# A change to a kernel

A Trainium2 kernel in raw Bass. Each change is traced through the code before it is run; then its result is given, and at the end why.

## The inputs

From the reference program:

~~~python
D_MODEL = 1024
BATCH = 1
SEQ = 512
DEPTH = 2
DEC_BATCH = 8
DEC_SEQ = 1
PAST_LEN = 1024
PAGE_SIZE = 128
HEAD_DIM = 64
ROT_DIM = HEAD_DIM // 4
ROPE_THETA = 500000.0
NSA_HEADS = 8
NSA_GROUPS = 2
NSA_HPG = NSA_HEADS // NSA_GROUPS
CMP_STRIDE = 16
CMP_BLOCK = 2 * CMP_STRIDE
SEL_BLOCK = 64
TOP_N = 16
WINDOW = 512
SB_HEADS = 4
FOX_HEADS = 4
FORGET_BIAS_INIT = 3.0
Q_BLOCK = 128
NSA_W = NSA_HEADS * HEAD_DIM
NSA_KV_W = NSA_GROUPS * HEAD_DIM
SB_W = SB_HEADS * HEAD_DIM
FOX_W = FOX_HEADS * HEAD_DIM
N_IN = NSA_W + 6 * NSA_KV_W + 3 * NSA_HEADS + 3 * SB_W + 3 * FOX_W + FOX_HEADS + 3 * D_MODEL
D_FF = ((8 * D_MODEL + 3 * 256 - 1) // (3 * 256)) * 256
SEL_FORCE_SCORE = 1.0e4
NEG_INF = -1.0e30
RMS_EPS = 1e-6
kernel_name = 'nsa_stickbreak_fox_hybrid_step'
~~~

The reference program's inputs, by name, type and shape:

~~~text
x_prompt: float32 [1, 512, 1024]
x_sample: float32 [8, 1, 1024]
cache_nsa_cmp_kv: float32 [2, 80, 128, 2, 2, 64]
cache_nsa_sel_kv: float32 [2, 80, 128, 2, 2, 64]
cache_sb_kv: float32 [2, 80, 128, 2, 4, 64]
cache_fox_kv: float32 [2, 80, 128, 2, 4, 64]
cache_fox_logf: float32 [2, 80, 128, 4]
state_nsa_win_kv: float32 [2, 8, 512, 2, 2, 64]
page_table: int32 [8, 8]
norm_mix_g: float32 [2, 1024]
norm_ffn_g: float32 [2, 1024]
norm_final_g: float32 [1024]
w_in: float32 [2, 1024, 5916]
b_forget: float32 [2, 4]
cmp_pos: float32 [2, 32, 64]
w_cmp_k: float32 [2, 2048, 64]
w_cmp_v: float32 [2, 2048, 64]
w_up_nsa: float32 [2, 512, 1024]
w_up_sb: float32 [2, 256, 1024]
w_up_fox: float32 [2, 256, 1024]
w_out: float32 [2, 1024, 1024]
w_ffn_gate: float32 [2, 1024, 2816]
w_ffn_up: float32 [2, 1024, 2816]
w_ffn_down: float32 [2, 2816, 1024]
~~~

## The kernel

This version passes the check below. Parts that the changes do not touch are left out, as marked.

~~~python
import concourse.bass as bass
from concourse import mybir
from contextlib import ExitStack
import numpy as np
P = 128
D = 1024
KD = D // P
SEQ, NS = 512, 8
T = SEQ + NS
H2 = T // 2
TT = SEQ // P
DEPTH = 2
PAST, PAGE = 1024, 128
NPG = PAST // PAGE
# ... lines 15 to 22 left out
DFF = 2816
NF = DFF // P
# ... lines 25 to 29 left out
NT = 22
# ... lines 31 to 45 left out
CHUNKS = ([("in", c) for c in range(6)] + [("cmp", 0)]
          + [x for h in range(2) for x in [("up", h)] + [("mg", h, b) for b in range(3)]]
          + [("out", 0), ("out", 1)] + [("ffn", j) for j in range(NF // 2)]
# ... lines 49 to 57 left out
USLOTS = 6
NKU = UNITS.index(("selv", 0, 0))
# ... lines 60 to 66 left out
_fx = TURNS.index((("fxk", 0, 0), 0))
# ... lines 68 to 71 left out
BEHIND = CHUNKS.index(("mg", 0, 0))
CMPT = 4 * NS
def in_order():
    dec = [("sc", 0), ("sc", 1), ("sc", 2)]
    last = {u[0]: n for n, (u, j) in enumerate(TURNS) if u[0][0] != "p"}
# ... lines 77 to 100 left out
    cutoff = parts.index(("turn", 41, 0))
# ... lines 102 to 116 left out
def w_dmas(ch):
    return {"cmp": 2, "up": 4, "ffn": 2}.get(ch[0], {("in", 0): 8, ("in", 2): 2}.get(ch, 1))
def u_dmas(u):
    return {"cmp": 4, "selk": 8, "selv": 8, "wink": 1, "winv": 1}.get(u[0], 4)
def layer_counts():
    items = len(ITEMS)
    ksteps = CMPT + len(TURNS)
    c = dict(sq_ready=2 * KD, sq_used=2 * KD, rs_ready=2, h_ready=2 * KD, x_upd=2 * KD,
             proj_ps=NT, proj_ev=NT, rot_ps=len(ROPE), rope_done=len(ROPE), nat_ps=len(NAT), nat_ev=len(NAT),
             new_ps=1, new_ev=1, gate_ps=1, gate_ev=1, gate_sig=1, lf_abs=1, lf_ln=1, lf_done=1, cum_ps=1, cum_ev=1,
             sig_dma=32, lf_in=16 * NS * NPG, out_dma=16 * (len(NAT) + len(STORED) + 2), q_ev=1, new_ready=1,
             kc_own=2, ck_ev=1, cvt_ps=1, cvt_ev=1,
             kt_ps=ksteps, kt_ev=ksteps, kt_ea=CMPT, cs_ps=16, cs_ev=8, cvs_ps=2, cvs_ev=2,
             s_ps=items, nm_ready=items, exp_done=items, rr_ready=items, p_scaled=items, pt_ps=2 * items,
             pt_ev_a=items, pt_ev_d=items, pv_done=2 * len(SOFT), o_ev=8,
             sbz_ps=4, sb_ln=4, sb_sp=4, sbc_ps=4, sb_w=4, sb_pv=4,
             smm=sum(KSTEPS[u[0]] for u in UNITS[:NKU] if u[0] in ("selk", "wink", "fxk", "sbk")),
# ... lines 134 to 140 stand in the diff
    ALU, ACT, AX = mybir.AluOpType, mybir.ActivationFunctionType, mybir.AxisListType
    PER = layer_counts()
    ctx = ExitStack()
    with ctx:
        def sb(name, shape, dt=f32):
            return ctx.enter_context(nc.sbuf_tensor(name, shape, dt))
        xT = sb("xT", [P, KD, T])
        hT = sb("hT", [P, KD, T])
        PT = sb("PT", [P, NT, T])
# ... lines 150 to 152 left out
        units = sb("units", [P, USLOTS, 1024])
# ... lines 154 to 183 left out
        s1 = sb("s1", [64, 32])
# ... lines 185 to 189 left out
        ps = ctx.enter_context(nc.psum_tensor("ps", [P, 8, 512], f32))
        def ar(at, *shape):
            n = int(np.prod(shape))
            v = arena[:, at:at + n]
            if len(shape) == 1:
                return v
            names = "abcd"[:len(shape)]
            return v.rearrange(f"p ({' '.join(names)}) -> p {' '.join(names)}", **dict(zip(names, shape)))
        posn = ar(5120, DEPTH, P)[0:STRIDE]
        sq, rs, rinv = ar(0, 2, T), ar(2 * T, T), ar(3 * T, T)
        ropet, knat, natS = ar(0, T), ar(T, len(NATV) + 2, TT * P), ar(T + 7 * 512 + 512, len(NAT), P)
        KC = arena[:, 0:4 * 8 * 162].rearrange("p (v g m n) -> p v g m n", v=2, g=G, m=8)
        W_OWN, W_POS = 2 * PAST // STRIDE, (2 * PAST + SEQ) // STRIDE
        cvT = ar(5184, 2, NCS)
# ... lines 204 to 207 left out
        SS, PTs, SW, PTw = ar(0, 1025), ar(1028, NPG, 64), ar(1544, 513), ar(2060, 4, 64)
        SF, PTf = ar(2320, 1025), ar(3348, NPG, 32)
        za, zsp, zw = ar(3604, 256), ar(3860, 256), ar(4116, NPG, 32)
        acc = ar(0, 256)
        ZS = arena[64:96, 0:1024]
        LFP = ar(4880, 512)[0:NS * NPG]
        KT = ar(5396, 2, 512)
        sg = [vnat[:, :, :, :].rearrange("p a b c -> p (a b c)")[:, i * T:(i + 1) * T] for i in range(2)]
# ... lines 216 to 222 stand in the diff
        identb, mcausal, mstrict, mcmpb = (maskb[:, i * P:(i + 1) * P] for i in range(4))
        ident, rot = C("ident"), C("rot")
        o0 = CONST["upper"][0]
        cum_fwd = cst[:, o0:o0 + 4 * P]
        o1 = CONST["ones"][0]
        cum_bwd = cst[:, o1:o1 + 8 * P]
        sems = {}
# ... lines 230 to 234 left out
        CREDIT = {name: PER[name] for name in ("down_ps", "v_sel", "v_fox", "v_sb")}
# ... lines 236 to 249 left out
        def at(eng, name, l, n):
            assert n >= 1, name
            return count(eng, l, PER[name], n + CREDIT.get(name, 0) + BASE.get(name, 0))
        def apart(eng):
            value = regs[eng.engine]["value"]
            eng.reg_add(value, value, 1)
            eng.reg_mul(value, value, 2)
        chunk_read, up, mg, ou = {}, 0, 0, 0
        for n, ch in enumerate(CHUNKS):
            k = ch[0]
# ... lines 260 to 266 stand in the diff
        for n, ch in enumerate(CHUNKS):
            cnt[n % RING] += 16 * w_dmas(ch)
            w_at.append(cnt[n % RING])
        w_per = cnt
        u_at, cnt, last_in = [], [0] * USLOTS, {}
        for n, u in enumerate(UNITS):
            cnt[n % USLOTS] += 16 * u_dmas(u)
# ... lines 274 to 284 left out
        def weights_in(eng, l, ch):
            n = CHUNKS.index(ch)
            eng.wait_ge(sems[f"w{n % RING}"], count(eng, l, w_per[n % RING], w_at[n]))
            return ring[:, n % RING, :]
        def unit_in(eng, l, u):
            n = UNITS.index(u)
            eng.wait_ge(sems[f"u{n % USLOTS}"], count(eng, l, u_per[n % USLOTS], u_at[n]))
            return units[:, n % USLOTS, :]
        def half(ap):
            return ap.rearrange("p (h t) -> p h t", h=2)
        def pair(b):
            return ps[:, b:b + 2, 0:H2]
        block = ctx.enter_context(nc.Block())
        @block.sync
        def _(sp):
            dma = sp.dma_start
            dma(cst[:, :], A["consts"][:, 0:NKEEP]).then_inc(sems["const_in"], 16)
            dma(hT[:, :, :].rearrange("p a b -> p (a b)")[:, 0:NCONST - NKEEP], A["consts"][:, NKEEP:NCONST]).then_inc(sems["const_in"], 16)
            dma(ar(0, TT, D), A["x_prompt"][0].rearrange("(t p) d -> p t d", p=P)).then_inc(sems["const_in"], 16)
            dma(ar(TT * D, D)[0:NS], A["x_sample"].rearrange("b s d -> (b s) d")).then_inc(sems["const_in"], 16)
# ... lines 305 to 313 left out
            def load_chunk(l, n):
                ch = CHUNKS[n]
# ... lines 316 to 323 left out
                if ch == ("in", 0):
# ... lines 325 to 328 left out
                elif ch == ("in", 2):
# ... lines 330 to 332 left out
                elif ch[0] == "in":
                    c0 = (0, 512, 1024, 1304, 1816, 2328)[ch[1]]
                    put(0, KD, 512, w_in[:, :, c0:c0 + 512])
                elif ch[0] == "cmp":
                    for j, w in enumerate(("w_cmp_k", "w_cmp_v")):
                        put(1024 * j, STRIDE, DH, A[w][l].rearrange("(m p) e -> p m e", p=P))
                elif ch[0] == "mg":
                    c0 = 2844 + ch[2] * D + ch[1] * 512
                    put(0, KD, 512, w_in[:, :, c0:c0 + 512])
                elif ch[0] == "up":
                    cs = slice(ch[1] * 512, ch[1] * 512 + 512)
# ... lines 344 to 351 left out
                elif ch[0] == "out":
# ... lines 353 to 361 left out
            def load_unit(l, n):
# ... lines 363 to 365 left out
                slot, sem = units[:, n % USLOTS, :], sems[f"u{n % USLOTS}"]
# ... lines 367 to 383 left out
                if kind == "fxk" and h == 1:
                    first = page(b * NPG)
# ... lines 386 to 395 left out
                else:
# ... lines 397 to 402 left out
                    first = page(b * NPG + h * k)
# ... lines 404 to 427 left out
        def _(pe):
# ... lines 429 to 431 left out
            pe.sem_inc(sems["down_ps"], PER["down_ps"])
# ... lines 433 to 435 left out
            for k in range(KD):
# ... lines 437 to 440 left out
                tp(ps[:, 2 * (k % 2) + 1, 0:NS], ar(TT * D, D)[0:NS, k * P:(k + 1) * P], NS).then_inc(sems["xt_ps"], 1)
# ... lines 442 to 444 left out
            def norm(l, w):
                pe.wait_ge(sems["x_upd"], count(pe, l, PER["x_upd"], w * KD + KD - 2))
                for k in range(KD):
                    pe.wait_ge(sems["sq_ready"], at(pe, "sq_ready", l, w * KD + k + 1))
                    mm(ps[:, 0, 0:H2], C("ones")[:, 0:P], sq[:, k % 2, 0:H2], start=k == 0, stop=k == KD - 1)
                    mm(ps[:, 1, 0:H2], C("ones")[:, 0:P], sq[:, k % 2, H2:T], start=k == 0, stop=k == KD - 1).then_inc(sems["sq_used"], 1)
            def tile(b, pairs, before=lambda k: None):
                n = len(pairs)
                for k, (w, a) in enumerate(pairs):
                    before(k)
                    mm(ps[:, b, 0:H2], w, a[:, 0:H2], start=k == 0, stop=k == n - 1)
                    last = mm(ps[:, b + 1, 0:H2], w, a[:, H2:T], start=k == 0, stop=k == n - 1)
                return last
            def project(l):
                def post(i):
                    pe.wait_ge(sems["proj_ev"], at(pe, "proj_ev", l, i + 1))
                    if i in ROPE:
# ... lines 462 to 467 left out
                        mm(ps[:, 5, 0:H2], rot, PT[:, i, H2:T], start=True, stop=True).then_inc(sems["rot_ps"], 1)
                def nat(i):
# ... lines 470 to 472 left out
                    if i in ROPE:
                        pe.wait_ge(sems["rope_done"], at(pe, "rope_done", l, ROPE.index(i) + 1))
# ... lines 475 to 479 left out
                for i in range(NT):
# ... lines 481 to 485 left out
                    for k in range(KD):
                        if i == 0:
                            pe.wait_ge(sems["h_ready"], at(pe, "h_ready", l, k + 1))
# ... lines 489 to 491 left out
                    if i == WINV:
                        pe.wait_ge(sems["rope_done"], at(pe, "rope_done", l, ROPE.index(WINK)))
# ... lines 494 to 670 left out
            def turn_s(l, n):
# ... lines 672 to 682 left out
                bank = ps[:, 4, :]
# ... lines 684 to 752 left out
            def zs(l, part):
# ... lines 754 to 759 left out
                elif part == 2:
                    pe.wait_ge(sems["z_sp"], at(pe, "z_sp", l, 1))
                    mm(ps[:, 5, 0:256], C("nupper"), zsp[:, :], start=True, stop=True, skip_group_check=True)
                    for k in range(1, NPG):
                        last = mm(ps[:, 5, 0:(NPG - k) * 32], C("nones"), zsp[:, k * 32:256], start=False, stop=True, skip_group_check=True)
                    last.then_inc(sems["zc_ps"], 1)
            def value_s(l, b, h):
                sk = dict(stop=True, skip_group_check=True)
# ... lines 768 to 781 left out
                bank = ps[:, 4 + 3 * (b % 2), :]
# ... lines 783 to 785 left out
                for j in range(4):
                    fox = mm(bank[64:96, 0:256], PTf[:, 4 * h + j, :], sf[:, j, :], start=h == 0 and j == 0, **sk)
                    stick = mm(bank[96:128, 0:256], zw[:, 4 * h + j, :], sb_[:, j, :], start=h == 0 and j == 0, **sk)
                    for i in range(each * j, each * (j + 1)):
                        sel = mm(bank[0:64, 0:P], pn[:, i, :], sn[:, i, :], start=h == 0 and i == 0, **sk)
# ... lines 791 to 793 left out
            def attend(l):
# ... lines 795 to 803 left out
                apart(pe)
                sk = dict(start=False, stop=True, skip_group_check=True)
# ... lines 806 to 812 left out
            def merge(l):
# ... lines 814 to 816 left out
                for hf in range(2):
                    w = weights_in(pe, l, ("up", hf))
                    for br in range(3):
                        k0 = (0, 4, 6)[br]
                        for c in range(4):
                            if n >= 4:
                                pe.wait_ge(sems["mt_ev"], at(pe, "mt_ev", l, n - 3))
                            tile(2 * (n % 4), [(w[:, (k0 + k) * 512 + c * P:(k0 + k) * 512 + (c + 1) * P], PT[:, t, :]) for k, t in enumerate(OT[br])]
                                 ).then_inc(sems["mt_ps"], 1)
                            n += 1
                    for br in range(3):
                        w = weights_in(pe, l, ("mg", hf, br)).rearrange("p (k n) -> p k n", k=KD)
                        for c in range(4):
                            pe.wait_ge(sems["mt_ev"], at(pe, "mt_ev", l, n - 3))
                            tile(2 * (n % 4), [(w[:, k, c * P:(c + 1) * P], hT[:, k, :]) for k in range(KD)]).then_inc(sems["mt_ps"], 1)
                            n += 1
                for hf in range(2):
                    w = weights_in(pe, l, ("out", hf)).rearrange("p (k n) -> p k n", k=KD)
                    for c in range(4):
                        if n < 52:
                            pe.wait_ge(sems["mt_ev"], at(pe, "mt_ev", l, n - 3))
                        else:
                            pe.wait_ge(sems["x_upd"], at(pe, "x_upd", l, n - 51))
                        if hf == 0 and c == 0:
                            pe.wait_ge(sems["u_ready"], at(pe, "u_ready", l, 8))
# ... lines 842 to 858 stand in the diff
                    for h in range(2):
                        w = weights_in(pe, l, ("down", n, h))[:, 0:NF // 2 * 256].rearrange("p (k n) -> p k n", k=NF // 2)
                        for k in range(NF // 2):
                            for c in range(2):
                                for t in range(2):
                                    last = mm(ps[:, 4 * (n % 2) + 2 * c + t, 0:H2], w[:, k, c * P:(c + 1) * P], PT[:, h * (NF // 2) + k, t * H2:(t + 1) * H2],
                                              start=h == 0 and k == 0, stop=h == 1 and k == NF // 2 - 1)
                        last.then_inc(sems["down_ps"], 1)
            with pe.Fori(0, DEPTH) as i:
# ... lines 868 to 874 left out
                ffn(l)
            norm(DEPTH, 0)
            for k in range(KD):
                pe.wait_ge(sems["h_ready"], at(pe, "h_ready", DEPTH, k + 1))
                if k >= 2:
                    pe.wait_ge(sems["y_ev"], k - 1)
                for t in range(TT):
                    tp(ps[:, 4 + 2 * (k % 2), t * P:(t + 1) * P], hT[:, k, t * P:(t + 1) * P], P)
                tp(ps[0:NS, 5 + 2 * (k % 2), 0:P], hT[:, k, SEQ:T], P).then_inc(sems["y_ps"], 1)
        @block.scalar
        def _(act):
            fn = nc.scalar.activation
            act.wait_ge(sems["const_ok"], 1)
            act.wait_ge(sems["init_z"], 2)
            def norm(l, w):
                for k in range(KD):
# ... lines 891 to 893 left out
                    fn(sq[:, k % 2, :], xT[:, k, :], ACT.Square).then_inc(sems["sq_ready"], 1)
                act.wait_ge(sems["sq_used"], at(act, "sq_used", l, (w + 1) * KD))
                fn(half(rs), pair(0), ACT.Sqrt, bias=epsb[:, 0:1], scale=1.0 / D).then_inc(sems["rs_ready"], 1)
            def project(l):
# ... lines 898 to 901 left out
                def store(n):
                    t = NAT[n]
                    act.wait_ge(sems["nat_ev"], at(act, "nat_ev", l, n + 1))
                    src = vnat[:, NATV.index(t), :, :] if t in NATV else rows(knat[:, NATK.index(t), :])
# ... lines 906 to 914 left out
                def gates():
                    act.wait_ge(sems["gate_ev"], at(act, "gate_ev", l, 1))
                    fn(gnat[:, :, 0:24], gnat[:, :, 0:24], ACT.Sigmoid)
                    fn(gsmp[:, 0:24], gsmp[:, 0:24], ACT.Sigmoid).then_inc(sems["gate_sig"], 1)
                    fn(lft[:, :, :], lfn[:, :, :], ACT.Abs)
                    fn(lfst[:, :], lfs[:, :], ACT.Abs).then_inc(sems["lf_abs"], 1)
                    act.wait_ge(sems["lf_abs"], at(act, "lf_abs", l, 1))
                    link(fn(lft[:, :, :], lft[:, :, :], ACT.Exp, scale=-1.0))
                    link(fn(lfst[:, :], lfst[:, :], ACT.Exp, scale=-1.0))
                    fn(lft[:, :, :], lft[:, :, :], ACT.Ln, bias=1.0)
                    fn(lfst[:, :], lfst[:, :], ACT.Ln, bias=1.0).then_inc(sems["lf_ln"], 1)
                stored = 0
                for i in range(NT):
                    act.wait_ge(sems["proj_ps"], at(act, "proj_ps", l, i + 1))
                    fn(half(PT[:, i, :]), pair(2 * (i % 2)), ACT.Copy, scale=SCALE if i in QTILES else 1.0).then_inc(sems["proj_ev"], 1)
# ... lines 930 to 974 left out
            def exponentials(l, n):
# ... lines 976 to 980 left out
                for hh in range(2):
                    last = fn(Pb[:, n % 2, hh, 0:w], ps[:, hh, 0:w], ACT.Exp, bias=nm[:, n % 2, hh:hh + 1], accum_out=sm[:, n % 2, hh:hh + 1])
                last.then_inc(sems["exp_done"], 1)
            def turn(l, n, hh):
# ... lines 985 to 990 left out
                if SOFT[u][1] == "cmp":
                    fn(PTb[0:NCP, 0, 0, i * P:(i + 1) * P], ps[0:NCP, 2, 0:P], ACT.Copy).then_inc(sems["pt_ev_a"], 1)
                else:
                    fn(PTb[:, 0, 0:i + 1, i * P:(i + 1) * P], ps[:, 2, 0:(i + 1) * P].rearrange("p (j c) -> p j c", c=P), ACT.Copy
                       ).then_inc(sems["pt_ev_a"], 1)
            def values(l, u):
                idx, br = SOFT[u]
                if br in ("win", "fox"):
                    act.wait_ge(sems["pv_done"], at(act, "pv_done", l, 2 * u + 2))
                    fn(PT[:, idx if idx < 4 else FXQ + idx - 4, 0:SEQ], ps[:, 3, :], ACT.Copy).then_inc(sems["o_ev"], 1)
            zp = ps[:, 0:3, :].rearrange("p b c -> p (b c)")[:, 0:1280]
            def stick(l, hd):
# ... lines 1003 to 1007 left out
                link(fn(zt, zp, ACT.Abs))
                link(fn(zt, zt, ACT.Exp, scale=-1.0))
                fn(zt, zt, ACT.Ln, bias=1.0).then_inc(sems["sb_ln"], 1)
            def behind(l, hd):
# ... lines 1012 to 1014 left out
                fn(wb, zp, ACT.Exp).then_inc(sems["sb_w"], 1)
            def stick_v(l, hd):
                if hd % 2:
                    act.wait_ge(sems["sb_pv"], at(act, "sb_pv", l, hd + 1))
                    fn(PT[:, SBQ + hd // 2, 0:SEQ], ps[:, 3, :], ACT.Copy).then_inc(sems["o_ev"], 1)
            def sc(l, part):
                if part == 0:
                    act.wait_ge(sems["sc_nm"], at(act, "sc_nm", l, 1))
                    fn(pc[:, 0:NCS], ps[0:64, 5, 64:64 + NCS], ACT.Exp, bias=s1[:, 0:1], accum_out=s1[:, 1:2]).then_inc(sems["sc_exp"], 1)
            def soft(l, i):
                S, rows = ((SS, 64), (SW, 64), (SF, 32))[i]
                act.wait_ge(sems["s_nm"], at(act, "s_nm", l, i + 1))
                fn(S[0:rows], S[0:rows], ACT.Exp, bias=s1[0:rows, 4 + 4 * i:5 + 4 * i], accum_out=s1[0:rows, 5 + 4 * i:6 + 4 * i]).then_inc(sems["s_exp"], 1)
            def zs(l, part):
                if part == 1:
                    act.wait_ge(sems["zt_ps"], at(act, "zt_ps", l, 1))
                    link(fn(za, ps[:, 7, 0:256], ACT.Abs))
                    link(fn(za, za, ACT.Exp, scale=-1.0))
                    fn(za, za, ACT.Ln, bias=1.0).then_inc(sems["z_abs"], 1)
                elif part == 3:
                    act.wait_ge(sems["z_sum"], at(act, "z_sum", l, 1))
                    fn(zw[:, :, :].rearrange("p j c -> p (j c)"), za, ACT.Exp).then_inc(sems["z_w"], 1)
# ... lines 1037 to 1040 left out
            def merge(l):
                for n in range(48):
                    act.wait_ge(sems["mt_ps"], at(act, "mt_ps", l, n + 1))
                    hf, m = n // 24, n % 24
                    if m < 12:
                        if n >= 24:
                            act.wait_ge(sems["u_ready"], at(act, "u_ready", l, 4))
                        fn(half(UP[:, m, :]), pair(2 * (n % 4)), ACT.Copy).then_inc(sems["mt_ev"], 1)
                    else:
                        k = 12 * hf + m - 12
                        if k >= 2:
# ... lines 1052 to 1062 stand in the diff
                norm(l, 0)
                project(l)
                compress(l)
                attend(l)
                merge(l)
                norm(l, 1)
                ffn(l)
# ... lines 1070 to 1072 left out
            act.dma_start(out["y_prompt"][0].rearrange("(t p) d -> p t d", p=P), PT[:, 0:8, :].rearrange("p a b -> p (a b)")[:, 0:4096]
                          .rearrange("p (t d) -> p t d", t=TT)).then_inc(sems["y_dma"], 16)
            act.dma_start(out["y_sample"].rearrange("b s d -> (b s) d"), PT[0:NS, 8:10, :].rearrange("p a b -> p (a b)")[:, 0:D]).then_inc(sems["y_dma"], 16)
# ... lines 1076 to 1078 left out
        def _(pool):
            with pool.Fori(0, DEPTH) as i0:
                l = in_layers(pool, i0)
                for n, (u, i) in enumerate(ITEMS):
# ... lines 1083 to 1085 left out
                    pool.wait_ge(sems["rr_ready"], at(pool, "rr_ready", l, n + 1))
                    apart(pool)
                    for hh in range(2):
                        p, one = Pb[:, b, hh, 0:w], rr[:, b, hh:hh + 1]
                        if br == "fox":
                            last = nc.gpsimd.tensor_scalar(p, p, one, None, ALU.mult)
                        else:
# ... lines 1093 to 1098 stand in the diff
            chain, layer = [0], [0]
            def link(ins):
                chain[0] += 1
                ins.then_inc(sems["dve_chain"], 1)
                dve.wait_ge(sems["dve_chain"], count(dve, layer[0], DVE_CHAIN, chain[0]))
            def own(ins, name, l, n):
                ins.then_inc(sems[name], 1)
                dve.wait_ge(sems[name], at(dve, name, l, n))
# ... lines 1107 to 1109 left out
            last = v.tensor_copy(maskb[:, P:4 * P], hT[:, :, :].rearrange("p a b -> p (a b)")[:, 0:3 * P])
# ... lines 1111 to 1115 left out
            for k in range(KD):
                dve.wait_ge(sems["xt_ps"], k + 1)
                v.tensor_copy(xT[:, k, 0:SEQ], ps[:, 2 * (k % 2), :])
                v.tensor_copy(xT[:, k, SEQ:T], ps[:, 2 * (k % 2) + 1, 0:NS]).then_inc(sems["x_upd"], 1)
# ... lines 1120 to 1122 left out
            def norm(l, w, g):
                dve.wait_ge(sems["rs_ready"], at(dve, "rs_ready", l, w + 1))
                link(v.reciprocal(rinv, rs))
                if w:
                    dve.wait_ge(sems["mt_ps"], at(dve, "mt_ps", l, 48))
                for k in range(KD):
                    v.scalar_tensor_tensor(hT[:, k, :], xT[:, k, :], g(k), rinv, ALU.mult, ALU.mult).then_inc(sems["h_ready"], 1)
            def project(l):
                def rope(i):
                    r = ROPE.index(i)
                    dve.wait_ge(sems["proj_ev"], at(dve, "proj_ev", l, i + 1))
                    dve.wait_ge(sems["rot_ps"], at(dve, "rot_ps", l, r + 1))
                    v.tensor_tensor(half(ropet), pair(4), half(C("sin")), ALU.mult)
                    link(v.tensor_tensor(PT[:, i, :], PT[:, i, :], C("cos"), ALU.mult))
                    v.tensor_tensor(PT[:, i, :], PT[:, i, :], ropet, ALU.add).then_inc(sems["rope_done"], 1)
                def nat(i):
                    n = NAT.index(i)
                    dve.wait_ge(sems["nat_ps"], at(dve, "nat_ps", l, n + 1))
                    dst = vnat[:, NATV.index(i), :, :].rearrange("p t c -> p (t c)") if i in NATV else knat[:, NATK.index(i), :]
                    v.tensor_copy(dst, ps[:, 6 + n % 2, :]).then_inc(sems["nat_ev"], 1)
                for i in range(NT + 2):
                    if i == WINK:
# ... lines 1145 to 1148 left out
                        v.tensor_tensor(lfn[:, :, :], gnat[:, :, 24:28], b.rearrange("p (a h) -> p a h", a=1).broadcast_to([P, TT, 4]), ALU.add)
                        v.tensor_tensor(lfs[:, :], gsmp[:, 24:28], b[0:NS, :], ALU.add).then_inc(sems["gate_ev"], 1)
# ... lines 1151 to 1160 left out
                for i, t in enumerate(NATV):
                    v.tensor_copy(vnew[:, i, :], natS[0:NS, NAT.index(t), :])
                dve.wait_ge(sems["gate_ev"], at(dve, "gate_ev", l, 1))
                dve.wait_ge(sems["lf_ln"], at(dve, "lf_ln", l, 1))
                v.scalar_tensor_tensor(lfn[:, :, :], lfn[:, :, :], 0.0, lft[:, :, :], ALU.min, ALU.subtract)
                v.scalar_tensor_tensor(lfs[:, :], lfs[:, :], 0.0, lfst[:, :], ALU.min, ALU.subtract).then_inc(sems["lf_done"], 1)
                for g in range(G):
                    r = slice(g * DH, (g + 1) * DH)
                    dst = qn[r, :, :].rearrange("p b c -> p (b c)")
                    for t in range(4):
                        v.tensor_copy(dst[:, g * 4 + t:g * 4 + t + 72 * 7 + 1:72], PT[r, t, SEQ:T])
                    for f in range(2):
                        c = 2 * f + g
                        v.tensor_copy(qs[r, f, :, :].rearrange("p b c -> p (b c)")[:, c:c + 36 * 7 + 1:36], PT[r, SBQ + f, SEQ:T])
                        last = v.tensor_copy(qf[r, f, :, :].rearrange("p b c -> p (b c)")[:, c:c + 36 * 7 + 1:36], PT[r, FXQ + f, SEQ:T])
                last.then_inc(sems["q_ev"], 1)
                dve.wait_ge(sems["cum_ps"], at(dve, "cum_ps", l, 1))
                v.tensor_scalar(ncum[:, :], ps[0:4, 4, :], -1.0, None, ALU.mult).then_inc(sems["cum_ev"], 1)
# ... lines 1179 to 1242 left out
            def stick(l, hd):
# ... lines 1244 to 1246 left out
                v.scalar_tensor_tensor(spb, zp, 0.0, zt, ALU.max, ALU.add).then_inc(sems["sb_sp"], 1)
            nb = NBLK
            def sc(l, part):
                if part == 0:
                    dve.wait_ge(sems["sc_ps"], at(dve, "sc_ps", l, 1))
                    v.tensor_reduce(s1[:, 0:1], ps[0:64, 5, 64:64 + NCS], AX.X, ALU.max, negate=True).then_inc(sems["sc_nm"], 1)
                elif part == 1:
# ... lines 1254 to 1256 left out
                    v.tensor_scalar(pc[:, 0:NCS], pc[:, 0:NCS], s1[:, 2:3], None, ALU.mult).then_inc(sems["sc_p"], 1)
# ... lines 1258 to 1270 left out
            def turn_s(l, n):
                u, j = TURNS[n]
                dve.wait_ge(sems["kt_ps"], at(dve, "kt_ps", l, CMPT + n + 1))
                bank = ps[:, 4, :]
# ... lines 1275 to 1280 left out
                elif u[0] == "p_sel":
                    v.tensor_copy(PTs[:, :, :].rearrange("p j c -> p (j c)"), bank).then_inc(sems["kt_ev"], 1)
                elif u[0] == "p_win":
                    v.tensor_copy(PTw[:, :, :].rearrange("p j c -> p (j c)"), bank[:, 0:256]).then_inc(sems["kt_ev"], 1)
                elif u[0] == "p_fox":
                    v.tensor_copy(PTf[:, :, :].rearrange("p j c -> p (j c)"), bank[:, 0:256]).then_inc(sems["kt_ev"], 1)
                elif u[0] == "p_new":
                    v.tensor_copy(DM[:, :], ps[0:NS, 4, 0:160]).then_inc(sems["kt_ev"], 1)
                else:
# ... lines 1290 to 1292 left out
                    v.tensor_copy(KT[:, m % 2, :], bank).then_inc(sems["kt_ev"], 1)
            SOFTS = ((SS, 64, 1024), (SW, 64, 512), (SF, 32, 1024))
            def soft(l, i):
# ... lines 1296 to 1298 left out
                if i == 0:
                    own(v.tensor_tensor(SS[0:64, 0:1024].rearrange("p (b c) -> p b c", c=64),
                                        ps[0:64, 6:8, :].rearrange("p a (b c) -> p (a b) c", c=64),
                                        t17[:, 2, 0:nb].rearrange("p (b a) -> p b a", a=1).broadcast_to([64, nb, 64]), ALU.add), "s_ev", l, 1)
                elif i == 1:
                    own(v.tensor_copy(SW[0:64, 0:512], ps[0:64, 6, :]), "s_ev", l, 2)
                else:
                    own(v.tensor_scalar(SF[0:32, 0:1024], ps[0:32, 6:8, :].rearrange("p a c -> p (a c)"), l32[:, 0:1], None, ALU.add), "s_ev", l, 3)
                c = 4 + 4 * i
                v.tensor_reduce(s1[0:rows, c:c + 1], S[0:rows], AX.X, ALU.max, negate=True).then_inc(sems["s_nm"], 1)
            def weigh_s(l, i):
# ... lines 1310 to 1312 left out
                link(v.reciprocal(s1[0:rows, c + 2:c + 3], s1[0:rows, c + 1:c + 2]))
                if i < 2:
                    link(v.tensor_tensor(s1[0:rows, c + 2:c + 3], s1[0:rows, c + 2:c + 3], g64[:, i + 1:i + 2], ALU.mult))
                own(v.tensor_scalar(S[0:rows], S[0:rows], s1[0:rows, c + 2:c + 3], None, ALU.mult), "s_p", l, i + 1)
                v.tensor_scalar(dg[0:rows, i, 0:rows], ident[0:rows, 0:rows], S[0:rows, n:n + 1], None, ALU.mult).then_inc(sems["dg"], 1)
            def zs(l, part):
                if part == 0:
                    v.tensor_copy(ZS, ps[32:64, 6:8, :].rearrange("p a c -> p (a c)")).then_inc(sems["s_ev"], 1)
                elif part == 2:
                    dve.wait_ge(sems["z_abs"], at(dve, "z_abs", l, 1))
                    own(v.scalar_tensor_tensor(zsp, ps[:, 7, 0:256], 0.0, za, ALU.max, ALU.add), "z_sp", l, 1)
                elif part == 3:
                    dve.wait_ge(sems["zc_ps"], at(dve, "zc_ps", l, 1))
                    link(v.tensor_copy(za, ps[:, 5, 0:256]))
                    v.tensor_tensor(za, za, ps[:, 7, 0:256], ALU.add).then_inc(sems["z_sum"], 1)
            def value_s(l, b, h):
# ... lines 1329 to 1334 left out
                for rows, w in ((slice(0, 64), P), (slice(64, 128), 256)):
                    o, mine = ps[rows, 4 + 3 * (b % 2), 0:w], C("mine")[rows, b:b + 1]
                    if b == 0:
                        last = v.tensor_scalar(acc[rows, 0:w], o, mine, None, ALU.mult)
                    else:
                        last = v.scalar_tensor_tensor(acc[rows, 0:w], o, mine, acc[rows, 0:w], ALU.mult, ALU.add)
                own(last, "acc_up", l, b + 1)
            def attend(l):
# ... lines 1343 to 1347 left out
                for g in range(G):
                    r = slice(g * DH, (g + 1) * DH)
                    for t in range(4):
                        v.tensor_copy(PT[r, t, SEQ:T], ps[r, 6, g * 4 + t:g * 4 + t + 57:8])
                    for f in range(2):
                        v.tensor_copy(PT[r, FXQ + f, SEQ:T], ps[r, 6, 64 + f * 16 + g:64 + f * 16 + g + 15:2])
                        last = v.tensor_copy(PT[r, SBQ + f, SEQ:T], ps[r, 6, 96 + f * 16 + g:96 + f * 16 + g + 15:2])
                last.then_inc(sems["so_ev"], 1)
            def merge(l):
                for k in range(24):
                    hf, br, c = k // 12, k % 12 // 4, k % 4
                    dve.wait_ge(sems["mt_ev"], at(dve, "mt_ev", l, 24 * hf + 12 + k % 12 + 1))
                    u = PT[:, UT[4 * hf + c], :]
                    if br == 0:
                        v.tensor_tensor(u, sg[k % 2], UP[:, 4 * br + c, :], ALU.mult).then_inc(sems["mul"], 1)
                        continue
                    own(v.tensor_tensor(UP[:, 4 * br + c, :], sg[k % 2], UP[:, 4 * br + c, :], ALU.mult), "mul", l, k + 1)
                    if br == 1:
                        link(v.tensor_tensor(u, u, UP[:, 4 * br + c, :], ALU.add))
                    else:
                        v.tensor_tensor(u, u, UP[:, 4 * br + c, :], ALU.add).then_inc(sems["u_ready"], 1)
                for n in range(8):
# ... lines 1370 to 1379 stand in the diff
                        v.tensor_tensor(half(xT[:, 2 * n + c, :]), half(xT[:, 2 * n + c, :]), pair(4 * (n % 2) + 2 * c), ALU.add).then_inc(sems["x_upd"], 1)
            with dve.Fori(0, DEPTH) as i:
                l = layer[0] = in_layers(dve, i)
                v.tensor_copy(gl[:, :, :], gam[:, bass.ds(2 * i, 2), :])
                v.tensor_copy(posL[:, :], posT[:, bass.ds(i, 1), :].rearrange("p a c -> p (a c)"))
                link(v.tensor_copy(bfl[:, :], bfb[:, bass.ds(i, 1), :].rearrange("p a c -> p (a c)")))
                norm(l, 0, lambda k: gl[:, 0, k:k + 1])
# ... lines 1387 to 1391 left out
                ffn(l)
# ... lines 1393 to 1396 left out
            yp = PT[:, 0:8, :].rearrange("p a b -> p (a b)")[:, 0:4096].rearrange("p (t d) -> p t d", t=TT)
            ysm = PT[0:NS, 8:10, :].rearrange("p a b -> p (a b)")[:, 0:D]
# ... lines 1399 to 1402 left out
def constants():
# ... lines 1404 to 1423 left out
    cos, sin = np.ones((P, T), np.float32), np.zeros((P, T), np.float32)
# ... lines 1425 to 1463 left out
~~~

## The check

Each version is built for the chip and then run in the instruction-level simulator with its race detector on. The run must end, and the outputs must be finite and agree with the reference within bounds. A version can fail by a data race, a semaphore race, a deadlock, NaN or inf, wrong values, a read of memory that it has not written, or a refusal by the build. The simulator fills memory that was never written with NaN and refuses most reads of bytes that still belong to an earlier tile. The race detector takes semaphore waits and drains, with what follows from them, as order. Queue order serves between TensorE's matmuls and transposes, except in the row-tile case below; on another engine it does not order a compute instruction's write after an earlier compute instruction's read, whatever the distance. It also counts as data races, when nothing orders them, two engines on one PSUM bank and 32-partition quadrant, reads included; two matmuls from different row tiles of one tiling mode into one bank and quadrant; and two Pool instructions in which different Q7 cores both read or both write the same 16 partitions, the cores being counted from each operand's start partition. A wait on an engine's compute instruction covers its earlier compute instructions. Most reads of SBUF or PSUM bytes last written under another tensor's name are refused, padding included.

## Change 1, to the kernel above

~~~diff
--- before.py
+++ after.py
@@ -134,7 +134,8 @@
              sc_ps=1, sc_nm=1, sc_exp=1, sc_p=1, pg_ps=1, drop=1, snew=3, s_ev=4, s_nm=3, s_exp=3, s_p=3,
              zt_ps=1, z_abs=1, z_sp=1, zc_ps=1, z_w=1, z_sum=1, dg=3,
              v_sel=2 * NS, v_fox=2 * NS, v_sb=2 * NS, acc_up=NS, so_ps=1, so_ev=1,
-             mt_ps=56, mt_ev=48, mul=24, u_ready=8, ffn_g=NF, ffn_s=NF, ffn_u=NF, hid=NF, down_ps=8)
+             mt_ps=56, mt_ev=48, mul=24, u_ready=8, t_sum=4, w_sum=4 * NF,
+             f_1=NF, f_11=NF, f_u=NF, f_22=NF, f_21=NF, f_12=NF, c_1=NF, c_u=NF, c_3=NF, d_11=NF, d_22=NF, d_12=NF, silu=2 * NF, hid=2 * NF, down_ps=8)
     return c
 def build(nc, A, out):
     f32, bf16, i32 = mybir.dt.float32, mybir.dt.bfloat16, mybir.dt.int32
@@ -216,7 +217,12 @@
         dg = ar(4372, 3, 64)[0:64]
         DM, pcT, t17 = ar(4564, 160)[0:NS], ar(4724, 64)[0:64], ar(4788, 4, 20)[0:64]
         UP = ar(0, 12, T)
-        fs = ar(0, 2, T)
+        FT = ar(0, 7, H2)
+        BT = ar(2080, 4, KD // 2, H2)
+        WS = [units[:, :, :].rearrange("p a b -> p (a b)")[:, 2048 * i:2048 * (i + 1)].rearrange("p (s k n) -> p s k n", s=4, k=KD // 2)
+              for i in range(3)]
+        def quarter(l):
+            return hT[:, 4 * (l // 2):4 * (l // 2) + 4, l % 2 * H2:(l % 2 + 1) * H2]
         def C(name, rows=P):
             a, n = CONST[name]
             return cst[0:rows, a:a + n]
@@ -260,7 +266,7 @@
             chunk_read[n] = {"in": lambda: ("proj_ps", (4, 8, None, 14, 18, 22)[ch[1]]), "cmp": lambda: ("cs_ps", 16),
                              "up": lambda: ("mt_ps", 24 * ch[1] + 12),
                              "mg": lambda: ("mt_ps", 24 * ch[1] + 12 + 4 * (ch[2] + 1)),
-                             "out": lambda: ("mt_ps", 48 + 4 * (ch[1] + 1)), "ffn": lambda: ("ffn_u", 2 * (ch[1] + 1)),
+                             "out": lambda: ("mt_ps", 48 + 4 * (ch[1] + 1)), "ffn": lambda: ("f_12", 2 * (ch[1] + 1)),
                              "down": lambda: ("down_ps", 2 * ch[1] + ch[2] + 1)}[k]()
         chunk_read[2] = ("gate_ps", 1)
         w_at, cnt = [], [0] * RING
@@ -842,17 +848,57 @@
                         tile(2 * (n % 4), [(w[:, k, c * P:(c + 1) * P], PT[:, UT[k], :]) for k in range(KD)]).then_inc(sems["mt_ps"], 1)
                         n += 1
             def ffn(l):
-                for i in range(NF):
-                    w = weights_in(pe, l, ("ffn", i // 2)).rearrange("p (j k n) -> p j k n", j=2, k=KD)
-                    c = slice((i % 2) * P, (i % 2 + 1) * P)
-                    if i >= 2:
-                        pe.wait_ge(sems["ffn_s"], at(pe, "ffn_s", l, i - 1))
-                    tile(2 * (i % 2), [(w[:, 0, k, c], hT[:, k, :]) for k in range(KD)],
-                         lambda k: pe.wait_ge(sems["h_ready"], at(pe, "h_ready", l, KD + k + 1)) if i == 0 else None).then_inc(sems["ffn_g"], 1)
-                    if i >= 2:
-                        pe.wait_ge(sems["hid"], at(pe, "hid", l, i - 1))
-                    tile(4 + 2 * (i % 2), [(w[:, 1, k, c], hT[:, k, :]) for k in range(KD)]).then_inc(sems["ffn_u"], 1)
-                pe.wait_ge(sems["hid"], at(pe, "hid", l, NF))
+                def product(bank, w, a, first=False):
+                    for k in range(KD // 2):
+                        last = mm(ps[:, bank, 0:H2], w[:, k, :], a[:, k, :], start=first and k == 0, stop=True, skip_group_check=True)
+                    return last
+                lo, hi = slice(0, P), slice(P, 2 * P)
+                for j in range(NF // 2):
+                    w = weights_in(pe, l, ("ffn", j)).rearrange("p (q k n) -> p q k n", q=2, k=KD)
+                    w1, w2, ws = w[:, :, 0:KD // 2], w[:, :, KD // 2:KD], [WS[(2 * j + q) % 3] for q in range(2)]
+                    def summed(q, s):
+                        pe.wait_ge(sems["w_sum"], at(pe, "w_sum", l, 4 * (2 * j + q) + s))
+                    def ready(name, n):
+                        if n >= 1:
+                            pe.wait_ge(sems[name], at(pe, name, l, n))
+                    for q in range(2):
+                        if j:
+                            if q == 0:
+                                ready("silu", 4 * (j - 1) + 3)
+                            else:
+                                ready("hid", 4 * (j - 1) + 3)
+                        else:
+                            pe.wait_ge(sems["h_ready"], at(pe, "h_ready", l, KD + KD // 2))
+                        product(3 * q, w1[:, q, :, lo], quarter(0), True).then_inc(sems["f_1"], 1)
+                    for q in range(2):
+                        if j:
+                            ready("d_11", 2 * (j - 1) + q + 1)
+                        else:
+                            pe.wait_ge(sems["h_ready"], at(pe, "h_ready", l, 2 * KD))
+                        product(3 * q + 1, w2[:, q, :, lo], quarter(2), True).then_inc(sems["f_11"], 1)
+                    for q in range(2):
+                        ready("t_sum", 1)
+                        summed(q, 1)
+                        ready("d_12", 2 * (j - 1) + q + 1)
+                        product(3 * q + 2, ws[q][:, 0], BT[:, 0], True)
+                    for q in range(2):
+                        ready("t_sum", 2)
+                        summed(q, 3)
+                        ready("c_1", 2 * j + q + 1)
+                        product(3 * q, ws[q][:, 2], BT[:, 1]).then_inc(sems["f_u"], 1)
+                    for q in range(2):
+                        ready("t_sum", 3)
+                        ready("c_u", 2 * j + q + 1)
+                        product(3 * q, ws[q][:, 1], BT[:, 2]).then_inc(sems["f_22"], 1)
+                    for q in range(2):
+                        ready("t_sum", 4)
+                        ready("c_3", 2 * j + q + 1)
+                        product(3 * q, w2[:, q, :, hi], BT[:, 3]).then_inc(sems["f_21"], 1)
+                    for q in range(2):
+                        summed(q, 4)
+                        ready("d_22", 2 * j + q + 1)
+                        product(3 * q + 2, ws[q][:, 3], quarter(3)).then_inc(sems["f_12"], 1)
+                pe.wait_ge(sems["hid"], at(pe, "hid", l, 2 * NF))
                 for n in range(4):
                     if n >= 2:
                         pe.wait_ge(sems["x_upd"], at(pe, "x_upd", l, KD + 2 * (n - 1)))
@@ -1052,11 +1098,23 @@
                             act.wait_ge(sems["mul"], at(act, "mul", l, k - 1))
                         fn(half(sg[k % 2]), pair(2 * (n % 4)), ACT.Sigmoid).then_inc(sems["mt_ev"], 1)
             def ffn(l):
-                for i in range(NF):
-                    act.wait_ge(sems["ffn_g"], at(act, "ffn_g", l, i + 1))
-                    if i >= 2:
-                        act.wait_ge(sems["hid"], at(act, "hid", l, i - 1))
-                    fn(half(fs[:, i % 2, :]), pair(2 * (i % 2)), ACT.Silu).then_inc(sems["ffn_s"], 1)
+                def copies(name, j, made, m):
+                    for q in range(2):
+                        act.wait_ge(sems[name], at(act, name, l, 2 * j + q + 1))
+                        fn(FT[:, (m, (4, 5, None, 6)[m])[q]], ps[:, 3 * q, 0:H2], ACT.Copy).then_inc(sems[made], 1)
+                def silu(name, j, m):
+                    act.wait_ge(sems[name], at(act, name, l, 2 * j + 1))
+                    fn(FT[:, m], ps[:, 0, 0:H2] if name == "f_21" else FT[:, m], ACT.Silu).then_inc(sems["silu"], 1)
+                for j in range(NF // 2):
+                    if j:
+                        act.wait_ge(sems["hid"], at(act, "hid", l, 4 * j))
+                    copies("f_1", j, "c_1", 0)
+                    copies("f_u", j, "c_u", 1)
+                    silu("d_11", j, 0)
+                    copies("f_22", j, "c_3", 3)
+                    silu("d_22", j, 3)
+                    silu("f_21", j, 2)
+                    silu("d_12", j, 1)
             with act.Fori(0, DEPTH) as i:
                 dl[0] = i
                 l = layer[0] = in_layers(act, i)
@@ -1093,6 +1151,25 @@
                             c = (idx + 4 * hh) * 3 + ("cmp", "sel", "win").index(br)
                             last = nc.gpsimd.tensor_scalar(p, p, one, gnat[:, i, c:c + 1], ALU.mult, ALU.mult)
                     last.then_inc(sems["p_scaled"], 1)
+                tt = nc.gpsimd.tensor_tensor
+                lo, hi = slice(0, P), slice(P, 2 * P)
+                for j in range(NF // 2):
+                    w = weights_in(pool, l, ("ffn", j)).rearrange("p (q k n) -> p q k n", q=2, k=KD)
+                    for q in range(2):
+                        g = 2 * j + q
+                        a11, a12, a21, a22 = (w[:, q, 0:4, lo], w[:, q, 4:8, lo], w[:, q, 0:4, hi], w[:, q, 4:8, hi])
+                        s1, s3, s2, s4 = (WS[g % 3][:, i] for i in range(4))
+                        if g >= 3:
+                            pool.wait_ge(sems["f_12"], at(pool, "f_12", l, g - 2))
+                        apart(pool)
+                        tt(s1, a21, a22, ALU.add).then_inc(sems["w_sum"], 1)
+                        tt(s3, a11, a21, ALU.subtract).then_inc(sems["w_sum"], 1)
+                        pool.wait_ge(sems["w_sum"], at(pool, "w_sum", l, 4 * g + 1))
+                        apart(pool)
+                        tt(s2, s1, a11, ALU.subtract).then_inc(sems["w_sum"], 1)
+                        pool.wait_ge(sems["w_sum"], at(pool, "w_sum", l, 4 * g + 3))
+                        apart(pool)
+                        tt(s4, a12, s2, ALU.subtract).then_inc(sems["w_sum"], 1)
         @block.vector
         def _(dve):
             v = nc.vector
@@ -1370,10 +1447,32 @@
                     dve.wait_ge(sems["mt_ps"], at(dve, "mt_ps", l, 48 + n + 1))
                     v.tensor_tensor(half(xT[:, n, :]), half(xT[:, n, :]), pair(2 * (n % 4)), ALU.add).then_inc(sems["x_upd"], 1)
             def ffn(l):
-                for i in range(NF):
-                    dve.wait_ge(sems["ffn_s"], at(dve, "ffn_s", l, i + 1))
-                    dve.wait_ge(sems["ffn_u"], at(dve, "ffn_u", l, i + 1))
-                    v.tensor_tensor(half(PT[:, i, :]), half(fs[:, i % 2, :]), pair(4 + 2 * (i % 2)), ALU.mult).then_inc(sems["hid"], 1)
+                own(v.tensor_tensor(BT[:, 0], quarter(1), quarter(0), ALU.subtract), "t_sum", l, 1)
+                v.tensor_tensor(BT[:, 1], quarter(3), BT[:, 0], ALU.subtract).then_inc(sems["t_sum"], 1)
+                own(v.tensor_tensor(BT[:, 2], quarter(3), quarter(1), ALU.subtract), "t_sum", l, 3)
+                v.tensor_tensor(BT[:, 3], quarter(2), BT[:, 1], ALU.subtract).then_inc(sems["t_sum"], 1)
+                for j in range(NF // 2):
+                    a, b, d = ([ps[:, 3 * q + i, 0:H2] for q in range(2)] for i in range(3))
+                    c11, c12, c22 = ((FT[:, i], FT[:, i2]) for i, i2 in ((0, 4), (1, 5), (3, 6)))
+                    def mult(m, other, name):
+                        i = (0, 3, 2, 1).index(m)
+                        dve.wait_ge(sems["silu"], at(dve, "silu", l, 4 * j + i + 1))
+                        dve.wait_ge(sems[name], at(dve, name, l, 2 * j + 2))
+                        v.tensor_tensor(PT[:, 2 * j + m // 2, m % 2 * H2:(m % 2 + 1) * H2], FT[:, m], other, ALU.mult).then_inc(sems["hid"], 1)
+                    for q in range(2):
+                        dve.wait_ge(sems["f_11"], at(dve, "f_11", l, 2 * j + q + 1))
+                        dve.wait_ge(sems["c_1"], at(dve, "c_1", l, 2 * j + q + 1))
+                        v.tensor_tensor(c11[q], c11[q], b[q], ALU.add).then_inc(sems["d_11"], 1)
+                    for q in range(2):
+                        dve.wait_ge(sems["c_3"], at(dve, "c_3", l, 2 * j + q + 1))
+                        v.tensor_tensor(c22[q], c22[q], d[q], ALU.add).then_inc(sems["d_22"], 1)
+                    mult(0, c11[1], "d_11")
+                    mult(3, c22[1], "d_22")
+                    mult(2, a[1], "f_21")
+                    for q in range(2):
+                        dve.wait_ge(sems["f_12"], at(dve, "f_12", l, 2 * j + q + 1))
+                        v.tensor_tensor(c12[q], c12[q], d[q], ALU.add).then_inc(sems["d_12"], 1)
+                    mult(1, c12[1], "d_12")
                 for n in range(4):
                     dve.wait_ge(sems["down_ps"], at(dve, "down_ps", l, 2 * n + 2))
                     for c in range(2):
~~~

### Trace

1. The diff, hunk by hunk.
 - `layer_counts`: drops `ffn_g`, `ffn_s`, `ffn_u`; adds 16 names such as `t_sum`, `w_sum`, `f_*`, `c_*`, `d_*`, `silu`; `hid` becomes 2·NF.
 - Buffers: `fs` gives way to `FT` (arena 0..1820) and `BT` (2080..6240). `WS` is three views of `units`, and `quarter` is a view of `hT`.
 - `chunk_read`: an ffn chunk is released by `f_12`.
 - PE `ffn`: seven half products per q in banks 3q, 3q+1, 3q+2.
 - ACT `ffn`: copies out of bank 3q, and four Silu.
 - Pool: four weight sums per g into `WS`.
 - DVE `ffn`: four `BT` sums, additions into `FT`, four multiplies into `PT`.

2. Algebra. `quarter(0..3)` is B11, B12, B21, B22. The Pool stores S1=A21+A22, S3=A11−A21, S2=S1−A11, S4=A12−S2 at slots 0, 1, 2, 3. DVE forms T1=B12−B11, T2=B22−T1, T3=B22−B12 and `quarter(2) − BT1` = B21−T2. Bank 3q passes through M1, M1+S2T2, +S3T3, +A22(B21−T2) = C21. Bank 3q+2 holds S1T1, then +S4B22. C11 = M1 copy + bank 3q+1, C22 = U3 copy + S1T1, C12 = U2 copy + S1T1 + S4B22. These are the right four blocks. `2 * j + m // 2` and `m % 2 * H2` put them in the right tile and token half.

3. Counts. With NF=22 there are 11 trips. `w_sum`: 4·22=88. `silu` and `hid`: 4·11=44=2·NF. Each `f_*`, `c_*`, `d_*` rises by 2 a trip, to 22. All equal the new table, so no per-layer threshold drifts. For j=0, `ready` skips n below 1; at j=10 PE's last `silu` wait is 4·9+3=39.

4. PSUM. Does the next trip overwrite an unread bank? At j=5, bank 0 waits `silu` 19, the third Silu of trip 4, which is the one reading `ps[:, 0, 0:H2]`. Bank 3 waits `hid` 19, the third multiply, which reads `a[1]`. Banks 1 and 4 wait `d_11`, banks 2 and 5 wait `d_12`. Within a trip `f_u` waits `c_1`, `f_22` waits `c_u`, `f_21` waits `c_3`, and `f_12` waits `d_22`. Every reader is finished before PE writes again. The `start=False` products continue in a bank whose first product had `start=True`; the Trainium skill's PSUM page allows a synchronised read in mid group, and each bank holds one group only.

5. Is bank 2+ free at j=0? The merge tiles were read by DVE additions counted in `x_upd`. The norm follows them, and PE waits `h_ready`, which is later on DVE. This closes.

6. Deadlock. ACT takes c_1, c_u, Silu d_11, c_3, Silu d_22, Silu f_21, Silu d_12. DVE takes d_11, d_22, mult 0, 3, 2, then d_12, mult 1. PE needs c_1, c_u, c_3, d_22 in turn. Silu d_11 needs only f_11 and c_1; d_22 needs c_3; f_12 needs d_22; d_12 needs f_12. No arrow returns. ACT's `hid` wait of 4j is met by trip j−1 alone. No cycle.

7. Pool. `tt(s2, s1, a11)` waits `w_sum` 4g+1, and s4 waits 4g+3, so both producers are complete. Slot reuse at g=3 waits `f_12` 1, the last read of WS[0]. PE waits 4g+1, 4g+3, 4g+4; slot 1 (S3) is covered by 4g+3. All operands are SBUF and start at partition 0, so the same core owns each partition.

8. Units against WS. At g=0 the Pool waits for ffn chunk 0, index 17. Its ring load follows release of an earlier chunk; `RING` is left out, but a merge chunk is released by `mt_ps`, after attention on PE. Layer 1's unit loads lie in omitted SP lines; nothing printed shows them early, and the verdict does not rest there. The name is `units` throughout, and Pool writes each slot before PE reads it.

9. FT, BT against older arena data. FT[0..3] covers `sq`, FT[4..5] covers `rs`, FT[6] covers the first half of `rinv`. FT[6] is written after `f_22`, itself after `h_ready` 2·KD, so DVE is done with `rinv`. BT covers part of `UP`, read by DVE in merge. DVE later waits `mt_ps` 49 and up, and PE's out tiles waited `u_ready` 8, so that write-after-read is ordered. FT reuse in a later trip is covered by `hid` 4j.

10. In-place DVE sums. `c11[q]` waits `c_1`; `mult(0, c11[1], "d_11")` waits `d_11` 2j+2, its own engine's result; c22 likewise with `c_3` and `d_22`; c12 waits `f_12`, which PE issues after its own `c_u` waits, and its multiply waits `d_12`. Closed.

11. Inputs of the first BT sum. Who writes `hT`? DVE's own norm: `v.scalar_tensor_tensor(hT[:, k, :], ...).then_inc(sems["h_ready"], 1)` for k=0..7. The removed DVE `ffn` never read `hT`; only PE did, behind `h_ready`. The new first line is `own(v.tensor_tensor(BT[:, 0], quarter(1), quarter(0), ALU.subtract), "t_sum", l, 1)`. `own` issues the instruction and waits afterwards. No DVE wait on `h_ready` stands in the norm or before this read. The norm's last waits are `dve_chain` for the reciprocal and `mt_ps` 48, both before the eight writes.

12. Could another wait order it? Nothing transitive can, since the norm's loop contains no wait after its first write. Lines 1387 to 1391 are left out; five lines are what project, compress, attend, merge and the second norm need, as in ACT's layer loop. The second sum is safe, because the `t_sum` 1 wait covers all earlier DVE instructions. So only the read of `hT` k=0..3 is exposed.

13. Does distance help? The write of k=3 has four DVE instructions between it and the read. The Trainium skill's VectorE page says the drain does not make a same-engine read after write safe, though one intervening op removed the measured staleness. The check, however, names waits and drains as order and gives queue order only to TensorE. The diff itself puts a wait (`t_sum` 3) before BT3 reads BT1, two instructions back.

14. Weighing. Algebra, banks, counts, Pool and arena reuse close. What remains is DVE's read of `hT` in `BT[:, 0]` against its own norm writes, present in each layer on every schedule. Under the stated ordering rule it should be reported as a data race. The doubt is whether the detector credits the distance of four instructions for a read after a write.

Verdict before the run: it fails with a data race (chance of passing: 33 in 100).

### Result

The version failed with a data race.

~~~text
RaceCondition: Single-core race (core 0)
READ(hT) without proper synchronization with prior op WRITE(hT) which is DVE instruction #622, but this READ is only synchronized with DVE instructions through #621.
Prior Instruction I-19937 : DVE TensorScalarPtr wait:S[mt_ps]>=R[DVE_wait_value] out=[dt.float32@hT_set:[[4160, 128], [1, 520]]] in=[dt.float32@xT_set:[[4160, 128], [1, 520]], dt.float32@gl_set+8:[[16, 128], [1, 1]], dt.float32@arena_set+1560:[[6500, 128], [1, 520]]] op0=AluOpType.mult reverse0=False op1=AluOpType.mult reverse1=False apply_transpose=False is_tensor_scalar_addr=False is_scalar_tensor_tensor=True is_tensor_tensor_scan=False negate_second_output=False  update:S[h_ready]++1
Current Instruction I-19945 : DVE TensorTensor out=[dt.float32@arena_set+2080:[[6500, 128], [1, 1040]]] in=[dt.float32@hT_set+260:[[4160, 128], [520, 4], [1, 260]], dt.float32@hT_set:[[4160, 128], [520, 4], [1, 260]]] op=AluOpType.subtract  update:S[t_sum]++1
~~~

## Trying a fix

Step 11 found this fault: writer I-19937, DVE #622, is the norm's k=0 write, carrying the `mt_ps` wait; reader I-19945 makes `BT[:, 0]` from `hT`. Synchronization stops at #621. DVE must wait for its own `h_ready`; 2·KD covers all four sums.

~~~diff
--- before.py
+++ after.py
@@ -1448,4 +1448,5 @@
                     v.tensor_tensor(half(xT[:, n, :]), half(xT[:, n, :]), pair(2 * (n % 4)), ALU.add).then_inc(sems["x_upd"], 1)
             def ffn(l):
+                dve.wait_ge(sems["h_ready"], at(dve, "h_ready", l, 2 * KD))
                 own(v.tensor_tensor(BT[:, 0], quarter(1), quarter(0), ALU.subtract), "t_sum", l, 1)
                 v.tensor_tensor(BT[:, 1], quarter(3), BT[:, 0], ALU.subtract).then_inc(sems["t_sum"], 1)
~~~

The second norm brings `h_ready` to 2·KD in each layer, so the wait covers all eight writes before the first sum. The eight increments need nothing that comes after the wait, so it cannot deadlock, and no count or buffer changes. The remaining risk is a fault that this early race hid, above all the next layer's unit loads into `units` while `WS` is live, whose lines are left out. The printed chains otherwise close. Chance of passing: 80 in 100.

The patched version passed the check.

The pass confirms that the wait removes the reported race and that the simulator reports nothing behind it; the patched version was not run on a chip. The patch cures the fault and keeps the whole change. `BT[:, 0]` reads k=0..3 only, yet now waits for all eight norm writes. No other printed place needs the same wait. The left-out unit loads named in the forecast as a risk raised no fault.

## Why change 1 failed

The deciding rule comes from the check: waits and drains, with what follows from them, are order, and among compute instructions queue order serves only between TensorE's matmuls and transposes, except between two matmuls from different row tiles of one tiling mode into one bank and quadrant. DVE's place in its own queue therefore does not order its read after its own write. Before the change these lines were safe because PE alone read `hT` in `ffn`, behind `h_ready`.

On a chip, harm is unlikely. The Trainium skill's VectorE page denies that the drain makes such a read safe, but one intervening DVE op removed the measured staleness, and here at least four intervene. This kernel's case is not run on a chip.

The trace in hindsight. The trace's verdict was right, and steps 11 and 12 decided it. Step 1 is false where it says "adds 16 names": the table gains 15 (`t_sum`, `w_sum`, six `f_*`, three `c_*`, three `d_*`, `silu`), since `hid` and `down_ps` already stood there.

The result settles the doubt that step 14 states: the detector gives no credit for distance, not even for the seven writes between k=0 and the read. Step 8 touched on left-out `RING` and unit-load lines; the patched version's pass shows no fault there in the simulator.

To carry over. When a change makes an engine other than TensorE read what it wrote itself, check that a wait or a drain on that engine stands before the read and covers the write, directly or through a chain of waits. A wait placed after the read does not order them, and a wait on another engine does so only if the reader then waits, before its read, for something ordered after it.
